# A change to a kernel

A Trainium2 kernel in raw Bass for eight cores. Each change is traced through the code before it is run; then its result is given, and at the end why.

## The inputs

From the reference program:

~~~python
D_MODEL = 2048
BATCH = 1
SEQ = 256
DEPTH = 1
DEC_BATCH = 8
DEC_SEQ = 4
PAST_LEN = 2048
PAGE_SIZE = 128
HEAD_DIM = 128
MLSTM_HEADS = 8
GDN_HEADS = 8
MLSTM_WIDTH = MLSTM_HEADS * HEAD_DIM
GDN_WIDTH = GDN_HEADS * HEAD_DIM
MIX_WIDTH = MLSTM_WIDTH + GDN_WIDTH
CONV_W = 4
N_META = 16
CHUNK = 64
D_FF = -(-8 * D_MODEL // (3 * 256)) * 256
EPS = 1e-6
IN_SIZES = (MLSTM_WIDTH,) * 4 + (MLSTM_HEADS,) * 2 + (GDN_WIDTH,) * 4 + (GDN_HEADS,) * 2
IN_COLS = sum(IN_SIZES)
kernel_name = "hymba_mlstm_gdn_decode_step"
_drawn_inputs = setup_inputs
def setup_inputs(seed: int = 0) -> dict:
    key = jax.random.key(seed)
    ks = jax.random.split(key, 32)
    f32 = jnp.float32
    nrm = lambda k, shape, s: jax.random.normal(k, shape, f32) * s
    gain = lambda k, shape: 1.0 + 0.05 * jax.random.normal(k, shape, f32)
    dt = jnp.exp(jax.random.uniform(ks[20], (DEPTH, GDN_HEADS), f32, np.log(1e-3), np.log(1e-1)))
    return {
        "x_prompt": nrm(ks[0], (BATCH, SEQ, D_MODEL), 1.0),
        "x_sample": nrm(ks[1], (DEC_BATCH, DEC_SEQ, D_MODEL), 1.0),
        "state_mlstm_C": nrm(ks[2], (DEPTH, DEC_BATCH, MLSTM_HEADS, HEAD_DIM, HEAD_DIM), 0.1),
        "state_mlstm_n": nrm(ks[3], (DEPTH, DEC_BATCH, MLSTM_HEADS, HEAD_DIM), 0.5),
        "state_mlstm_m": 2.0 + nrm(ks[4], (DEPTH, DEC_BATCH, MLSTM_HEADS), 1.0),
        "state_gdn_S": nrm(ks[5], (DEPTH, DEC_BATCH, GDN_HEADS, HEAD_DIM, HEAD_DIM), 0.05),
        "state_gdn_conv": nrm(ks[6], (DEPTH, DEC_BATCH, CONV_W - 1, 3 * GDN_WIDTH), 0.5),
        "meta_tokens": nrm(ks[7], (N_META, D_MODEL), 1.0),
        "norm_pre_mix": gain(ks[8], (DEPTH, D_MODEL)),
        "norm_post_mix": gain(ks[9], (DEPTH, D_MODEL)),
        "norm_pre_ffn": gain(ks[10], (DEPTH, D_MODEL)),
        "norm_post_ffn": gain(ks[11], (DEPTH, D_MODEL)),
        "w_in": nrm(ks[12], (DEPTH, D_MODEL, IN_COLS), D_MODEL ** -0.5),
        "mlstm_b_i": nrm(ks[13], (DEPTH, MLSTM_HEADS), 0.1),
        "mlstm_b_f": 3.0 + nrm(ks[14], (DEPTH, MLSTM_HEADS), 0.5),
        "mlstm_norm": gain(ks[15], (DEPTH, MLSTM_HEADS, HEAD_DIM)),
        "gdn_conv_w": nrm(ks[16], (DEPTH, CONV_W, 3 * GDN_WIDTH), CONV_W ** -0.5),
        "gdn_A_log": jnp.log(jax.random.uniform(ks[17], (DEPTH, GDN_HEADS), f32, 1.0, 16.0)),
        "gdn_dt_bias": jnp.log(jnp.expm1(dt)),
        "gdn_norm": gain(ks[18], (DEPTH, GDN_HEADS, HEAD_DIM)),
        "w_out": nrm(ks[19], (DEPTH, MIX_WIDTH, D_MODEL), MIX_WIDTH ** -0.5),
        "w_gate_up": nrm(ks[21], (DEPTH, D_MODEL, 2 * D_FF), D_MODEL ** -0.5),
        "w_down": nrm(ks[22], (DEPTH, D_FF, D_MODEL), D_FF ** -0.5),
    }
def setup_inputs(seed=0):
    import zlib
    import numpy as np
    out = dict(_drawn_inputs(seed))
    spreads = {}
    factors = {}
    for name, (base, spread) in spreads.items():
        noise = np.random.default_rng([zlib.crc32(name.encode()), seed]).standard_normal(out[name].shape)
        drawn = base * np.exp(spread * noise) if base else spread * noise
        out[name] = __import__('jax').numpy.asarray(drawn.astype(out[name].dtype))
    for name, factor in factors.items():
        out[name] = (out[name] * factor).astype(out[name].dtype)
    return out
~~~

## The kernel

This version passes the check below. Parts that the changes do not touch are left out, as marked.

~~~python
from contextlib import ExitStack
import numpy as np
import concourse.bass as bass
from concourse import mybir
F32 = mybir.dt.float32
F32R = mybir.dt.float32r
U8 = mybir.dt.uint8
ALU = mybir.AluOpType
ACT = mybir.ActivationFunctionType
CORES = 8
P = 128
D = 2048
KT = D // P
H = 8
DEC = 4
META, SEQ = 16, 256
NP = META + SEQ
OWN_P = SEQ // CORES
OWN = OWN_P + DEC
TAPS = 4
HALO = TAPS - 1
# ... lines 22 to 24 left out
TP = 3 * P
OWN0 = T - OWN
HQ = HALO + OWN
LO = 64
# ... lines 29 to 36 left out
DVE_LEVELS = 5
SQUARES = -(-T // 32) * 32
LEVELS = 7
# ... lines 40 to 45 stand in the diff
Y_SAMPLE = NP + HALO
B_GB, B_G, B_EG, B_E, B_R, B_IN = 0, T, T + OWN, T + 2 * OWN, T + 2 * OWN + 1, T + 3 * OWN + 1
B_W = B_IN + DEC
K_G, K_EG, K_E, K_R, K_IN = (x - B_G for x in (B_G, B_EG, B_E, B_R, B_IN))
GATE_COLS = 7
# ... lines 51 to 55 left out
def constant_tables():
# ... lines 57 to 59 left out
    cols = {"ident": np.eye(P), "ones": np.ones((P, P)), "mean": np.full((P, P), 1.0 / P)}
# ... lines 61 to 69 left out
    group = np.where(j < OWN_P, 0, np.where(j < OWN, 1, 2))
# ... lines 71 to 100 left out
_, CONST_AT, _, _, _ = constant_tables()
CONST_W = max(b for _, b in CONST_AT.values())
class Steps:
    def __init__(self, sem, names):
        self.sem, self.names, self.done = sem, names.split(), 0
    def at(self, it, name):
        return it * len(self.names) + self.names.index(name) + 1
    def step(self, name):
        assert self.names[self.done % len(self.names)] == name, (name, self.names[self.done % len(self.names)])
        self.done += 1
        return self.sem, 1
def need(eng, *steps):
    for c, it, name in steps:
        if it >= 0:
            eng.wait_ge(c.sem, c.at(it, name))
U_OUT = 8 * H
U_FF = U_OUT + KT
FF_ORDER = [("gu", 0, i) for i in range(8)]
# ... lines 119 to 126 left out
LAST_W = 2048 // LAST_PARTS
UNITS = U_FF + len(FF_ORDER)
OUT_ORDER = [x for h in range(H) for x in (h, H + h)]
# ... lines 130 to 136 stand in the diff
    return u >= U_OUT or u % 8 <= T3
def places(early, late, extra=()):
    where, before, last = [], [], [-1] * early
    turn = list(range(early))
    for u in range(UNITS):
        if u == U_OUT + early:
# ... lines 143 to 151 left out
        last[s] = u
    return where, before
MIX_AT = U_FF + RAW_SLOTS + LATE_RAW
STATES_AT = (MIX_AT + 1, MIX_AT + 2)
RAW_PLACES = RAW_SLOTS + LATE_RAW + 1 + len(STATES_AT)
RAW_AT, RAW_BEFORE = places(RAW_SLOTS, LATE_RAW, (MIX_AT,) + STATES_AT)
RAW_USE = [RAW_AT[:u + 1].count(RAW_AT[u]) for u in range(UNITS)]
HI_AHEAD = HI_SLOTS
SPLIT = [u for u in range(UNITS) if is_split(u)]
# ... lines 161 to 179 stand in the diff
    for x in order:
        if isinstance(x, int):
            n += x
# ... lines 183 to 187 left out
def build_layer(nc, A, O):
    with ExitStack() as ctx:
        def sb(name, shape, dt=F32, c=ctx):
            return c.enter_context(nc.sbuf_tensor(name, shape, dt))
        def sem(name):
            return ctx.enter_context(nc.semaphore(name))
        raw_w = ExitStack()
        raw = [sb(f"raw{i}", [P, 2048], F32, raw_w) for i in range(RAW_SLOTS)]
        raw_w.close()
        wlo = [sb(f"wlo{i}", [P, 2048], F32R) for i in range(RAW_SLOTS)]
        whi = [sb(f"whi{i}", [P, 2048], F32R) for i in range(HI_SLOTS)]
# ... lines 199 to 210 left out
        head_sel = sb("head_sel", [H, H, P], F32, early)
# ... lines 212 to 220 left out
        mix = sb("mix", [P, KT, LO + OWN], F32R)
        cst = sb("cst", [P, CONST_W])
        joins = sb("joins", [P, 2 * LEVELS, T // 2], U8)
        norms = sb("norms", [P, 4 * KT + 2 * H])
# ... lines 225 to 241 left out
        cols = sb("cols", [P, 3, GATE_COLS, H])
        rows_b = sb("rows_b", [H, B_W])
        m_out = sb("m_out", [H, 2])
        def C(name, rows=P):
            a, b = CONST_AT[name]
            return cst[0:rows, a:b]
        ident, ones, mean = C("ident"), C("ones"), C("mean")
# ... lines 249 to 263 left out
        kn, qn, qeg = l_("kn", [P, TP]), l_("qn", [P, OWN]), l_("qeg", [P, OWN])
        dec, dec_own = l_("dec", [P, T]), l_("dec_own", [P, OWN])
        nat, pb, tinv, uinv = (l_(n, [P, TP]) for n in ("nat", "pb", "tinv", "uinv"))
        kh_tok = l_("kh_tok", [P, 4, P])
        vb_tok, wv = l_("vb_tok", [P, 3, P]), l_("wv", [P, 3, P])
        chunk = l_("chunk", [P, 2, P])
        bct = l_("bct", [P, B_W - B_G])
        osq, g_mix, gates_zo, g_gate = l_("osq", [P, OWN]), l_("g_mix", [P, OWN]), l_("gates_zo", [P, 2, OWN]), l_("g_gate", [P, OWN])
# ... lines 272 to 274 left out
        hm, hsq, m_mix = l_("hm", [P, P]), l_("hsq", [P, P]), l_("m_mix", [P, OWN])
# ... lines 276 to 308 left out
        mp = sb("mp", [H, 1])
        m8 = sb("m8", [H, 1])
        a_neg = sb("a_neg", [H, 1])
# ... lines 312 to 318 stand in the diff
        stored, states_out, y_stored, ffn_pads = sem("stored"), sem("states_out"), sem("y_stored"), sem("ffn_pads")
        a_pool = Steps(sem("a_pool"), "eps upad sq0 sq1 once zst zcs pads")
        a_act = Steps(sem("a_act"), "sq2 sq3 uo ln r rc0 rc1 ea abs exp ln1 bexp iexp em eg end wl kh")
        a_dve = Steps(sem("a_dve"), "xn0 xn1 xn2 xn3 ulo gates z0 z1 z2 z3 li0 li1 yf0 yf1 yf2 an lf lb sp lfv lgv bsc gsc c t8 mx ng msc rown it wlp wls ngg kh0 kh1 kh2 kh3"
                      + " gb gown egi nb bc mo joins cols")
        a_pe = Steps(sem("a_pe"), "gates ss rc sel cols")
        ev = Steps(sem("ev"), "t tqq tqs tqz tqm")
        kv = Steps(sem("kv"), "gk gv mk mv")
        n_pe = Steps(sem("n_pe"), "tq")
        n_pool = Steps(sem("n_pool"), "padq pad save saveq samp sampq")
        n_conv = Steps(sem("n_conv"), " ".join(f"c{c}{i}" for c in "qkv" for i in range(TAPS)))
        n_dve = Steps(sem("n_dve"), "kp ks qp qs vp vs")
        n_act = Steps(sem("n_act"), "k1 k2 k3 esq v1 v2 v3")
        lvs = range(1, LEVELS)
        g_pe = Steps(sem("g_pe"), names_in(ROUND, False))
        g_act = Steps(sem("g_act"), "ln rs decx deco z1 z2 z3 vb0 vb1 vb2 osq oln ors mixhi")
        g_dve = Steps(sem("g_dve"), "bct e0 e1 e2 eo kn qn qeg nat qkd u0 t0 p1 t1 u1 kh0 kh1 p2 t2 u2 kh2 kh3 p3 t3 u3 p4 t4 u4 gate p5 t5 u5 p6 u6"
                      " w0 s1 x1 w1 s2 x2 w2 ss sp omul omix mixlo")
        g_pool = Steps(sem("g_pool"), "ui")
        m_pe = Steps(sem("m_pe"), names_in(ROUND, True))
        m_act = Steps(sem("m_act"), "exp v01 v2 absd hsq ln rs mixhi")
        m_dve = Steps(sem("m_dve"), "e0 e1 e2 kw0 kw1 kw2 kw3 pm qi dmax drec h hr cp cn mix mixlo")
        o_act = Steps(sem("o_act"), "rows0 rows2 sq0 sq1 ln r uhi sqx ln2 r2")
        o_dve = Steps(sem("o_dve"), "rows1 rows3 sum zw zr x1 uw ulo sum2 sum3")
        o_pe = Steps(sem("o_pe"), "sel0 sel1 sel2 sel3 ss ss2")
        f_act = Steps(sem("f_act"), "g e l s hi")
        f_dve = Steps(sem("f_dve"), "u a h lo")
        f_pe = Steps(sem("f_pe"), "sel")
        e_act = Steps(sem("e_act"), "rows0 rows2 sq0 sq1 ln r")
        e_dve = Steps(sem("e_dve"), "rows1 rows3 sum zw zr y")
# ... lines 349 to 355 stand in the diff
        def arrival(u, n):
            return (last_in[n], 16) if u == UNITS - 1 else (raw_in[RAW_AT[u]], 16 * RAW_USE[u])
        def split_hi(act, u):
            if HI_BEFORE[u] >= 0:
                act.wait_ge(unit_done, HI_BEFORE[u] + 1)
# ... lines 361 to 384 stand in the diff
            return wlo[RAW_AT[u]][:, a:b]
        def halves(buf, lv, odd, a, n):
            return buf[:, a:a + n].rearrange("p (b two s) -> p b two s", two=2, s=1 << lv)[:, :, odd, :]
# ... lines 388 to 402 left out
        def _(sp):
# ... lines 404 to 406 left out
            for u in range(UNITS):
# ... lines 408 to 413 left out
                if RAW_BEFORE[u] >= 0:
                    sp.wait_ge(unit_done, RAW_BEFORE[u] + 1)
# ... lines 416 to 422 left out
                for n, (a, b) in enumerate(parts_of(u)):
                    sp.dma_start(raw[RAW_AT[u]][:, a:b], src[:, a:b]).then_inc(arrival(u, n)[0], 16)
# ... lines 425 to 438 left out
        def _(pool):
            pool.memset(eps_c[:, 0:1], EPS)
            pool.memset(r_own[:, :], 0.0)
            pool.memset(eps_c[:, 1:2], 1.0).then_inc(*a_pool.step("eps"))
            pool.memset(u_own[:, :, HQ:LO].bitcast(F32), 0.0).then_inc(*a_pool.step("upad"))
            for q in (0, 1):
                need(pool, (a_dve, 0, f"xn{q}"))
                pool.tensor_tensor(four(x_t, q), four(x_t, q), four(x_t, q), ALU.mult).then_inc(*a_pool.step(f"sq{q}"))
            need(pool, (a_pe, 0, "ss"))
            pool.memset(mix[:, :, OWN:LO].bitcast(F32), 0.0).then_inc(*a_pool.step("once"))
            pool.memset(stage[:, :, 0:HALO], 0.0).then_inc(*a_pool.step("zst"))
            pool.memset(cs[:, :, 0:FRONT], 0.0).then_inc(*a_pool.step("zcs"))
            pool.memset(km[:, 0:FRONT], 0.0)
            pool.memset(km[:, T:TP], 0.0)
            pool.memset(vm[:, 0:FRONT], 0.0).then_inc(*a_pool.step("pads"))
# ... lines 454 to 464 left out
            def identities(h):
                need(pool, (g_pe, h - 1, "w2"))
                pool.tensor_tensor(uinv[:, 0:T], C("ident3"), C("ident3"), ALU.mult).then_inc(*g_pool.step("ui"))
# ... lines 468 to 479 left out
            for h in range(H):
                last_rows(h)
                if h:
                    store_states(h - 1)
# ... lines 484 to 492 stand in the diff
            pool.memset(sums2[:, OWN:LO], 0.0)
# ... lines 494 to 500 stand in the diff
                                                         engine=mybir.EngineType.Activation))
            act.dma_start(norms[:, :], A["norms"]).then_inc(norms_in, 16)
            act.dma_start(cst[:, :], A["table"]).then_inc(const_in, 16)
            def runner(own, it):
                def s(name, out, in_, fn, *needs, dep=True, **kw):
                    need(act, *needs)
                    if dep and own.done:
                        act.wait_ge(own.sem, own.done)
# ... lines 509 to 522 left out
            def own_rows(h):
                act.wait_ge(unit_done, 8 * h + T3 + 1)
                need(act, (n_pe, h - 1, "tq"), (a_act, 0, "rc1"))
                runner(ev, h)("t", q_rows[:, :], psum[0:LO + HQ, 2, :], ACT.Copy, dep=False, scale=r_own[0:LO + HQ, :])
            def own_columns(h):
                s = runner(ev, h)
                t = psum[:, 2, 0:4 * HQ].rearrange("p (q t) -> p q t", q=4)
                need(act, (n_pe, h, "tq"), (n_conv, h - 1, "cq3"), (n_pool, h - 1, "sampq"))
                s("tqq", stage_q[:, 0:HALO + OWN_P], t[:, 0, 0:HALO + OWN_P], ACT.Copy, dep=False)
                s("tqs", stage_q[:, 2 * HALO + OWN_P:], t[:, 0, HALO + OWN_P:HQ], ACT.Copy, dep=False)
                need(act, (g_dve, h - 2, "gate"), (m_dve, h - 2, "qi"), (m_pe, h - 2, "num"))
                s("tqz", zo[:, h % 2, :, :], t[:, 1::2, HALO:HQ], ACT.Copy, dep=False)
                s("tqm", qm[:, h % 2, :], t[:, 2, HALO:HQ], ACT.Copy, dep=False, scale=QS)
            def swish(h, c):
                s = runner(n_act, h)
                at = slice(0, YW) if c == "v" else slice(YW, Y_ALL)
                part = lambda t: t[:, :, :].rearrange("p c n -> p (c n)")[:, at]
                s(c + "1", part(sg), part(y), ACT.Exp, (n_conv, h, "cq3"), (n_conv, h, f"c{c}3"), scale=-1.0)
                s(c + "2", part(sg), part(sg), ACT.Ln, bias=one)
                s(c + "3", part(sg), part(sg), ACT.Exp, scale=-1.0)
            def squares_kq(h):
                runner(n_act, h)("esq", sq[:, :], cs[:, 0, :], ACT.Square, (n_dve, h, "qs"), (g_dve, h - 1, "qn"))
# ... lines 545 to 549 left out
            a("bexp", beta[:, 0, :], yf[:, 2, :], ACT.Exp, (a_dve, 0, "lb"))
            own_rows(0)
            a("iexp", rows_b[:, B_IN:B_W], rows_b[:, B_IN:B_W], ACT.Exp, (a_dve, 0, "it"))
            a("em", col_src[:, 6, OWN0:T], m_row[:, OWN0:T], ACT.Exp, (a_dve, 0, "msc"), scale=-1.0)
            a("eg", beta[:, 1, :], g_row[:, :], ACT.Exp, (a_dve, 0, "gsc"))
            a("end", rows_b[:, B_E:B_E + 1], g_row[:, 2 * P - 1:2 * P], ACT.Exp)
# ... lines 556 to 577 stand in the diff
                        todo.pop(0)[1]()
                return go
            for h in range(H):
# ... lines 581 to 583 left out
                b4, b5, b6, b7 = (psum[:, n, :] for n in range(4, 8))
# ... lines 585 to 617 left out
            def half(t, n):
                return t[:, 8 * n:8 * n + 8, :]
            def squares_of_rows(s, rows_at, at, pe_steps):
                for n in (0, 2):
                    if rows_at:
                        act.wait_ge(unit_done, UNITS + n)
# ... lines 624 to 628 left out
            act.wait_ge(unit_done, U_FF)
# ... lines 630 to 637 left out
            for i, (kind, g, j) in enumerate(FF_ORDER):
# ... lines 639 to 644 left out
                if kind == "gu" and j == 7:
                    act.wait_ge(unit_done, u + 1)
# ... lines 647 to 650 left out
                if i in HIDDEN_AT:
# ... lines 652 to 657 left out
                    if gg >= 2:
                        act.wait_ge(unit_done, down_done(gg - 2))
# ... lines 660 to 665 left out
        def _(pe):
            def mm(out, a, b, start=True, stop=True):
                return pe.matmul(out, a, b, start=start, stop=stop, skip_group_check=True)
# ... lines 669 to 688 left out
            def unit_part(h, part):
                i = next(i for i in range(8) if part < DONE[i])
                n, at = 8 * h + i, part - (DONE[i - 1] if i else 0)
                if i <= T3:
                    if at == 0:
                        pe.wait_ge(*lo_of(n))
                    if i == T0 and at == 0:
                        need(pe, (ev, h - 1, "tqm"), (a_dve, 0, "ulo"), (a_act, 0, "uo"), (a_pool, 0, "upad"))
                    for j in (2 * at, 2 * at + 1):
                        k = 4 * (i - T0) + j
                        ins = own_tokens(2, u_own[:, k, :], HQ, n, 512 * j, k == 0, k == KT - 1)
                    if at == 1:
                        ins.then_inc(unit_done, 1)
                    return
                bank = 0 if i in (GK, MK) else 1
                if at == 0:
                    pe.wait_ge(*arrival(n, 0))
                    need(pe, *{GK: [(kv, h - 1, "mk")], GV: [(kv, h - 1, "mv")], MK: [(kv, h, "gk")], MV: [(kv, h, "gv")]}[i])
                for k in (2 * at, 2 * at + 1):
                    ins = all_tokens(psum[:, bank, 0:TU], raw[RAW_AT[n]][:, k * P:k * P + P], k, k == 0, k == KT - 1)
                if at == 7:
                    ins.then_inc(unit_done, 1)
            def transpose_own(h):
                need(pe, (ev, h, "t"))
                for q in range(4):
                    ins = mm(psum[:, 2, q * HQ:q * HQ + HQ], q_rows[:, q * P:q * P + P], C("sel", LO + HQ))
                ins.then_inc(*n_pe.step("tq"))
            def out_part(x, bank):
                u = U_OUT + x
# ... lines 718 to 726 stand in the diff
            for part in range(DONE[T0]):
                unit_part(0, part)
            need(pe, (a_act, 0, "r"))
            for at in (0, LO):
                ins = mm(psum[at:at + HQ, 3, TU:TU + 1], r_all[0:1, TU - HQ:TU], ones[0:1, 0:1])
            ins.then_inc(*a_pe.step("rc"))
            need(pe, (a_dve, 0, "gates"), (a_act, 0, "rc1"))
# ... lines 734 to 740 stand in the diff
            def token_columns():
                need(pe, (a_dve, 0, "bc"), (a_act, 0, "kh"))
                for t in range(3):
                    for q in range(GATE_COLS):
                        c0 = (t * GATE_COLS + q) * H
# ... lines 746 to 752 stand in the diff
                S_in = states[:, h, CN:CNS]
                def ss():
# ... lines 755 to 777 stand in the diff
                        need(pe, (g_dve, h, f"t{lv - 1}"))
                        if lv == LEVELS - 1:
                            for _, s0, n in extents(lv):
                                m = s0 + n // 2
                                ins = mm(b4[n // 2:n, s0 // 2:m - s0 // 2], nat[0:n // 2, m:s0 + n], tinv[0:n // 2, s0:m])
# ... lines 783 to 803 left out
                def w0():
                    need(pe, (g_act, h, "vb2"), (g_dve, h, f"u{LEVELS - 1}"))
                    mm(b5[:, 0:P], uinv[:, 0:P], vb_tok[:, 0, :]).then_inc(*g_pe.step("w0"))
                def s1():
                    need(pe, (g_dve, h, "w0"))
                    mm(b6[:, 0:P], kh_tok[:, 0, :], wv[:, 0, :]).then_inc(*g_pe.step("s1"))
                def x1():
                    need(pe, (g_dve, h, "s1"))
                    mm(b4[:, 0:P], kn[:, P:2 * P], chunk[:, 0, :]).then_inc(*g_pe.step("x1"))
                def w1():
                    need(pe, (g_dve, h, "x1"))
                    mm(b5[:, P:2 * P], uinv[:, P:2 * P], vb_tok[:, 1, :]).then_inc(*g_pe.step("w1"))
                def s2():
                    need(pe, (g_dve, h, "w1"))
                    mm(b6[:, P:2 * P], kh_tok[:, 1, :], wv[:, 1, :]).then_inc(*g_pe.step("s2"))
                def x2():
# ... lines 820 to 822 left out
                    mm(b4[OWN_P:OWN, 0:P], kn[:, OWN0 + OWN_P:T], S_in).then_inc(*g_pe.step("x2"))
                def w2():
                    need(pe, (g_dve, h, "x2"))
                    mm(b5[0:OWN, 2 * P:3 * P], uinv[0:OWN, 2 * P:T], vb_tok[0:OWN, 2, :]).then_inc(*g_pe.step("w2"))
                def o():
# ... lines 828 to 830 left out
                    mm(b4[:, a:a + OWN_P], chunk[:, 1, :], qeg[:, 0:OWN_P], False, False)
                    mm(b4[:, a + OWN_P:a + OWN], S_in, qeg[:, OWN_P:OWN], False, True).then_inc(*g_pe.step("o"))
                def st():
                    mm(b6[:, 2 * P:3 * P], kh_tok[0:OWN, 2, :], wv[0:OWN, 2, :])
                    mm(b6[:, 3 * P:4 * P], kh_tok[0:OWN, 3, :], wv[0:OWN, 2, :]).then_inc(*g_pe.step("st"))
                def ms():
# ... lines 837 to 843 stand in the diff
                def m_sc():
                    need(pe, (ev, h, "tqm"))
                    for t in range(3):
                        ins = mm(b7[0:TILE[t][2], TP + t * OWN:TP + t * OWN + OWN], km[:, tokens(t)], qm[:, h % 2, :])
                    ins.then_inc(*m_pe.step("sc"))
                def m_trv():
# ... lines 850 to 852 left out
                    ins.then_inc(*m_pe.step("trv"))
                def m_num():
                    need(pe, (m_act, h, "v2"), (m_dve, h, "qi"))
                    pe.wait_ge(states_in, 16)
                    for t, _, n in TILE:
                        mm(b7[0:OWN, 0:CN], sc_p[0:n, t, :], v_tok[0:n, t, :], t == 0, False)
                    mm(b7[OWN_P:OWN, 0:CN], qi[:, :], states[:, h, 0:CN], False, True).then_inc(*m_pe.step("num"))
                def m_st():
                    need(pe, (m_dve, h, "h"))
                    for t, _, n in TILE:
                        mm(b7[:, 0:CN], kw[0:n, t, :], v_tok[0:n, t, :], t == 0, t == 2)
# ... lines 864 to 870 stand in the diff
                    steps[f"p{lv}"], steps[f"q{lv}"] = p(lv), q(lv)
                return steps
            for h in range(H):
                last = h == H - 1
                steps, part = round_steps(h), 0
                for x in ROUNDS[h]:
# ... lines 877 to 892 stand in the diff
                    out_part(x, bank)
            def to_channels(bank, counter, act_rows, dve_rows):
                for n in range(4):
                    need(pe, (dve_rows if n % 2 else act_rows, 0, f"rows{n}"))
                    for k in range(4 * n, 4 * n + 4):
                        ins = mm(psum[:, bank + k // 8, (k % 8) * OWN:(k % 8) * OWN + OWN], y_rows[:, k * P:k * P + P], C("sel", LO + OWN)[:, 0:OWN])
                    ins.then_inc(*counter.step(f"sel{n}"))
            def mean_square(bank, counter, name):
                mm(psum[:, bank, 0:OWN], mean, sums[:, :]).then_inc(*counter.step(name))
# ... lines 902 to 912 left out
            for i, (kind, g, j) in enumerate(FF_ORDER):
# ... lines 914 to 922 left out
                else:
                    if j == 0:
                        need(pe, (f_dve, g, "lo"))
                    for n in range(4):
                        if n and u == UNITS - 1:
                            ins.then_inc(unit_done, 1)
                            lo, count = lo_of(u)
                            pe.wait_ge(lo, count + n)
                        ins = own_tokens(4 + n, h_st[:, g % 2, j, :], OWN, u, 512 * n, g == 0 and j == 0, g == FG - 1 and j == 3)
                ins.then_inc(unit_done, 1)
                if i == 1:
                    need(pe, (o_dve, 0, "sum3"))
                    mm(psum[0:LO + OWN, 6, 0:1], sums2[:, :], mean[:, 0:1]).then_inc(*o_pe.step("ss2"))
# ... lines 936 to 941 left out
        def _(dve):
            copy, tt, ts, stt = dve.tensor_copy, dve.tensor_tensor, dve.tensor_scalar, dve.scalar_tensor_tensor
            def runner(own, it):
                def s(name, op, *args, dep=True, **kw):
                    if dep and own.done:
                        dve.wait_ge(own.sem, own.done)
# ... lines 948 to 952 left out
            for q in range(4):
# ... lines 954 to 956 left out
                ins.then_inc(*a_dve.step(f"xn{q}"))
# ... lines 958 to 987 left out
            s0 = slice(T - DEC, T - DEC + 1)
# ... lines 989 to 1009 left out
            def take(h, i):
                dve.wait_ge(unit_done, 8 * h + i + 1)
                s = runner(kv, h)
                if i == GK or i == GV:
                    need(dve, (n_pool, h - 1, "samp"), (a_pool, 0, "zst"))
                    c = i - GK
                    tt(stage[:, c, HALO:HALO + NP], psum[:, c, 0:NP], r_all[:, 0:NP], ALU.mult)
                    s("gk" if i == GK else "gv", tt, stage[:, c, SAMPLE_AT:], psum[:, c, NP:TU], r_all[:, NP:TU], ALU.mult, dep=False)
                elif i == MK:
                    need(dve, (m_pe, h - 1, "sc"), (a_pool, 0, "pads"))
                    s("mk", tt, km[:, FRONT:T], psum[:, 0, 0:TU], r_all[:, :], ALU.mult, dep=False)
                else:
                    need(dve, (m_pe, h - 1, "trv"))
                    s("mv", tt, vm[:, FRONT:T], psum[:, 1, 0:TU], r_all[:, :], ALU.mult, dep=False)
            def convolve(h, c, taps):
                s = runner(n_conv, h)
                ch = "qkv".index(c)
                if c == "q":
                    need(dve, (ev, h, "tqs"), (n_pool, h, "padq"))
                    src, dst, n = stage_q, y[:, Y_OF["q"], 0:HQ], HQ
                else:
                    need(dve, (kv, h, "g" + c), (n_pool, h, "pad"))
                    src, dst, n = stage[:, ch - 1], y[:, Y_OF[c], :], YW
                for i in taps:
                    at = (i * 3 + ch) * H + h
                    w = convw[:, at:at + 1]
                    if i == 0:
                        s(f"c{c}0", ts, dst, src[:, 0:n], w, None, ALU.mult)
                    else:
                        s(f"c{c}{i}", stt, dst, src[:, i:i + n], w, dst, ALU.mult, ALU.add)
# ... lines 1040 to 1045 stand in the diff
                s(c + "s", tt, cs[:, ch, T - DEC:T], y[:, yc, Y_SAMPLE:], sg[:, yc, Y_SAMPLE:], ALU.mult, dep=False)
                if c == "k":
                    yq = Y_OF["q"]
                    s("qp", tt, cs[:, 0, T:T + OWN_P], y[:, yq, 0:OWN_P], sg[:, yq, 0:OWN_P], ALU.mult, dep=False)
                    s("qs", tt, cs[:, 0, T + OWN_P:T + OWN], y[:, yq, OWN_P + HALO:HQ], sg[:, yq, OWN_P + HALO:HQ], ALU.mult, dep=False)
# ... lines 1051 to 1074 stand in the diff
                        todo.pop(0)[1]()
# ... lines 1076 to 1082 stand in the diff
                kept = lambda k, n=OWN: bct[:, k:k + n]
                cap_own = lambda t: C("cap_own")[:, t * OWN:t * OWN + OWN]
                group = lambda n: C("group", OWN)[:, n:n + 1]
                if h == 0:
                    need(dve, (a_pe, 0, "cols"))
# ... lines 1088 to 1096 stand in the diff
                g("kn", tt, kn[:, 0:T], cs[:, 0, 0:T], sq[:, 0:T], ALU.mult, dep=False)
                g("qn", stt, qn[:, :], cs[:, 0, T:T + OWN], QS, sq[:, T:T + OWN], ALU.mult, ALU.mult, dep=False)
                g("qeg", tt, qeg[:, :], qn[:, :], kept(K_EG), ALU.mult)
# ... lines 1100 to 1119 left out
                def evacuate(lv):
# ... lines 1121 to 1123 left out
                    g(f"p{lv}", copy, halves(pb, lv, 0, 0, w), blocks(b4[:, 0:w // 2], lv), dep=False)
                evacuate(1)
                go(before["q1"])
                need(dve, (g_pe, h, "q1"))
# ... lines 1128 to 1140 stand in the diff
                join(3)
                need(dve, (m_pe, h, "sc"), (m_act, h, "exp"))
                for t in range(2):
                    m(f"kw{t}", ts, kw[:, t, :], b7[:, t * P:t * P + P], col(t, 1), None, ALU.mult, dep=False)
# ... lines 1145 to 1194 left out
                need(dve, (m_pe, h, "st"))
                m("cp", copy, p_states[:, h, 0:CN], b7[:, 0:CN], dep=False)
                m("cn", stt, states[:, h, 0:CN], states[:, h, 0:CN], kept(K_IN + DEC - 1, 1), b7[:, CN:2 * CN], ALU.mult, ALU.add, dep=False)
                go(before["ms"])
                need(dve, (g_act, h, "ors"))
# ... lines 1200 to 1206 stand in the diff
                need(dve, (m_act, h, "mixhi"))
                m("mixlo", tt, mix[:, h, LO:LO + OWN], m_mix[:, :], mix[:, h, 0:OWN].bitcast(F32), ALU.subtract, dep=False)
                go(99)
            def sum_squares(s, name, out):
                s(name, dve.tensor_reduce, out, zsq[:, :, :].rearrange("p k t -> p t k"), mybir.AxisListType.X, ALU.add, dep=False)
            o = runner(o_dve, 0)
            dve.wait_ge(unit_done, U_FF)
# ... lines 1214 to 1231 left out
            for i, (kind, g, j) in enumerate(FF_ORDER):
                u = U_FF + i
                if kind == "gu" and j == 7:
                    dve.wait_ge(unit_done, u + 1)
# ... lines 1236 to 1238 left out
                if i in HIDDEN_AT:
                    gg = HIDDEN_AT[i]
                    s = runner(f_dve, gg)
                    by_j = lambda b: psum[:, b, 0:4 * OWN].rearrange("p (j t) -> p j t", j=4)
                    need(dve, (f_act, gg, "s"))
                    s("a", tt, fa[:, :, :], fe[:, :, :], by_j(2), ALU.mult)
# ... lines 1245 to 1251 stand in the diff
                dve.wait_ge(unit_done, UNITS + n)
                e(f"rows{n}", copy, y_rows[:, 512 * n:512 * n + 512], psum[0:LO + OWN, 4 + n, :], dep=False)
            need(dve, (e_act, 0, "sq1"))
# ... lines 1255 to 1262 left out
def lay_out(inputs):
    g = lambda name: np.asarray(inputs[name])
    table, _, joins, scan, head_sel = constant_tables()
# ... lines 1266 to 1268 left out
    for h in range(H):
        c = lambda base: by_tiles(w[:, base + h * P:base + h * P + P])
        mq, mk, mv, mo = (c(i * W1) for i in range(4))
# ... lines 1272 to 1293 left out
    for core in range(CORES):
# ... lines 1295 to 1306 left out
def put_together(results):
    y = [r["y_t"].transpose(1, 0, 2).reshape(D, OWN).T for r in results]
    C = lambda s: s[:, :, 0:P].transpose(1, 0, 2)
    n = lambda s: s[:, :, P].T
    S = lambda s: s[:, :, CN:].transpose(1, 0, 2)
    conv = lambda c: c.transpose(3, 1, 2, 0).reshape(HALO, 3 * W1)
    last = results[-1]
# ... lines 1314 to 1329 left out
~~~

## The check

Each version is built for the chip and then run in the instruction-level simulator with its race detector on. The run must end, and the outputs must be finite and agree with the reference within bounds. A version can fail by a data race, a semaphore race, a deadlock, NaN or inf, wrong values, a read of memory that it has not written, or a refusal by the build. The simulator fills memory that was never written with NaN and refuses most reads of bytes that still belong to an earlier tile. The race detector takes semaphore waits and drains, with what follows from them, as order. Queue order serves between TensorE's matmuls and transposes, except in the row-tile case below; on another engine it does not order a compute instruction's write after an earlier compute instruction's read, whatever the distance. It also counts as data races, when nothing orders them, two engines on one PSUM bank and 32-partition quadrant, reads included; two matmuls from different row tiles of one tiling mode into one bank and quadrant; and two Pool instructions in which different Q7 cores both read or both write the same 16 partitions, the cores being counted from each operand's start partition. A wait on an engine's compute instruction covers its earlier compute instructions. Most reads of SBUF or PSUM bytes last written under another tensor's name are refused, padding included.

## Change 1, to the kernel above

~~~diff
--- before.py
+++ after.py
@@ -40,6 +40,7 @@
 TILE = [(0, 0, P), (1, P, P), (2, 2 * P, OWN)]
 CN = P + 1
 CNS = CN + P
+TRO = 300
 STAGE_W = HALO + NP + HALO + DEC
 SAMPLE_AT = HALO + NP + HALO
 YW = STAGE_W - HALO
@@ -130,7 +131,6 @@
 T0, T3, GK, GV, MK, MV = 0, 3, 4, 5, 6, 7
 DONE = [2, 4, 6, 8, 16, 24, 32, 40]
 TQ_AT = 10
-OWN_ROUND = DONE[MV] - DONE[GV]
 RAW_SLOTS, HI_SLOTS = 8, 4
 LATE_RAW = 3
 def is_split(u):
@@ -161,19 +161,12 @@
 HI_COUNT = {u: n + 1 for n, u in enumerate(SPLIT)}
 HI_AT = {u: n % HI_SLOTS for n, u in enumerate(SPLIT)}
 HI_BEFORE = {u: SPLIT[n - HI_SLOTS] if n >= HI_SLOTS else -1 for n, u in enumerate(SPLIT)}
-def lo_by_pool(u):
-    return u == UNITS - 4 or U_OUT <= u < U_OUT + KT - 2 and (u - U_OUT) % 3 != 1
-LO_COUNT = {}
-_n = {True: 0, False: 0}
-for _u in SPLIT:
-    _n[lo_by_pool(_u)] += 1
-    LO_COUNT[_u] = _n[lo_by_pool(_u)]
-POOL_PIECES = 4
+LO_COUNT = HI_COUNT
 ROUND = ["bc", "ss", 2, "kk", "trk", 2, "p1", 1, "q1", 2, "p2", 1, "q2", 3, "p3", 1, "q3", "trv", "m_trk", "m_sc", 2,
          "p4", 1, "q4", 3, "p5", 1, "q5", "m_trv", 2, "p6", 1, "q6", "m_num", 2,
          "w0", 1, "s1", 1, "x1", 2, "w1", 1, "s2", 1, "x2", 2, "w2", 1, "o", "st", "m_st", 2, "ms", "m_tro", 99]
 FIRST_ROUND = ["cols"] + ROUND
-LAST_ROUND = [2 * x if isinstance(x, int) and n > ROUND.index("q4") else x for n, x in enumerate(ROUND)]
+LAST_ROUND = [x + (x + 1) // 2 if isinstance(x, int) else x for x in ROUND]
 ROUNDS = [FIRST_ROUND] + [ROUND] * (H - 2) + [LAST_ROUND]
 def parts_before(order):
     n, found = 0, {}
@@ -312,7 +305,7 @@
         psum = ctx.enter_context(nc.psum_tensor("psum", [P, 8, 512], F32))
         raw_in = [sem(f"raw_in{i}") for i in range(RAW_PLACES)]
         last_in = [sem(f"last_in{i}") for i in range(LAST_PARTS)]
-        hi_done, lo_pool, lo_dve, unit_done = sem("hi_done"), sem("lo_pool"), sem("lo_dve"), sem("unit_done")
+        hi_done, lo_done, unit_done = sem("hi_done"), sem("lo_done"), sem("unit_done")
         x_in = [sem(f"x_in{i}") for i in range(4)]
         norms_in, const_in, small_in, joins_in, gates_in, states_in, x_own_in = (sem(n) for n in (
             "norms_in", "const_in", "small_in", "joins_in", "gates_in", "states_in", "x_own_in"))
@@ -349,7 +342,7 @@
         e_pe = Steps(sem("e_pe"), "sel0 sel1 sel2 sel3 ss")
         block = ctx.enter_context(nc.Block())
         def lo_of(u):
-            return (lo_pool if lo_by_pool(u) else lo_dve), LO_COUNT[u]
+            return lo_done, LO_COUNT[u]
         def parts_of(u):
             w = LAST_W if u == UNITS - 1 else 2048
             return [(a, a + w) for a in range(0, 2048, w)]
@@ -361,24 +354,17 @@
             for n, (a, b) in enumerate(parts_of(u)):
                 act.wait_ge(*arrival(u, n))
                 act.activation(whi[HI_AT[u]][:, a:b], raw[RAW_AT[u]][:, a:b], ACT.Copy).then_inc(hi_done, 1)
-        def split_lo_pool(pool, u):
-            pool.wait_ge(hi_done, HI_COUNT[u])
-            w = 2048 // POOL_PIECES
-            for a in range(0, 2048, w):
-                ins = pool.tensor_tensor(wlo[RAW_AT[u]][:, a:a + w], raw[RAW_AT[u]][:, a:a + w], whi[HI_AT[u]][:, a:a + w].bitcast(F32),
-                                         ALU.subtract)
-            ins.then_inc(lo_pool, 1)
         def split_lo(eng, u):
             for n, (a, b) in enumerate(parts_of(u)):
                 eng.wait_ge(hi_done, HI_COUNT[u] + n)
                 eng.tensor_tensor(wlo[RAW_AT[u]][:, a:b], raw[RAW_AT[u]][:, a:b], whi[HI_AT[u]][:, a:b].bitcast(F32),
-                                  ALU.subtract).then_inc(lo_dve, 1)
+                                  ALU.subtract).then_inc(lo_done, 1)
         def split_half(dve, u, half):
             dve.wait_ge(hi_done, HI_COUNT[u])
             at = slice(1024 * half, 1024 * half + 1024)
             ins = dve.tensor_tensor(wlo[RAW_AT[u]][:, at], raw[RAW_AT[u]][:, at], whi[HI_AT[u]][:, at].bitcast(F32), ALU.subtract)
             if half:
-                ins.then_inc(lo_dve, 1)
+                ins.then_inc(lo_done, 1)
         def w_hi(u, a, b):
             return whi[HI_AT[u]][:, a:b]
         def w_lo(u, a, b):
@@ -484,9 +470,6 @@
                 if h + 1 < H:
                     cached_rows(h + 1)
                     identities(h + 1)
-            for u in range(U_OUT, U_FF):
-                if lo_by_pool(u):
-                    split_lo_pool(pool, u)
             need(pool, (g_dve, H - 1, "mixlo"), (m_dve, H - 1, "mixlo"), (g_act, H - 1, "mixhi"), (m_act, H - 1, "mixhi"))
             store_states(H - 1)
             pool.memset(u2[:, :, OWN:LO].bitcast(F32), 0.0)
@@ -494,7 +477,6 @@
             pool.memset(h_st[:, :, :, OWN:LO].bitcast(F32), 0.0).then_inc(ffn_pads, 1)
             need(pool, (n_pool, H - 1, "sampq"))
             pool.dma_start(O["conv"], conv_out[:, :, :, :]).then_inc(stored, 16)
-            split_lo_pool(pool, UNITS - 4)
         @block.scalar
         def _(act):
             act.add_instruction(mybir.InstLoadActFuncSet(name=nc.get_next_instruction_name(), act_func_set_id=EXP_LN_SET,
@@ -556,22 +538,22 @@
             a("wl", col_src[:, 1, 0:T], col_src[:, 1, 0:T], ACT.Exp, (a_dve, 0, "wls"))
             a("kh", col_src[:, 5, 0:T], col_src[:, 5, 0:T], ACT.Exp, (a_dve, 0, "kh3"))
             own_columns(0)
+            split_hi(act, 8)
+            split_hi(act, 9)
             swish(0, "k")
             squares_kq(0)
+            split_hi(act, 10)
+            swish(0, "v")
+            split_hi(act, 11)
             def filling(h):
                 hi = lambda g, i: (lambda: split_hi(act, 8 * g + i))
-                todo = [(5, lambda: swish(h, "v"))]
-                if h == 0:
-                    todo += [(0, hi(1, 0))]
+                todo = []
                 if h + 1 < H:
-                    todo += [(1, hi(h + 1, 1)), (2, hi(h + 1, 2)), (6, hi(h + 1, 3)), (DONE[T3] + OWN_ROUND, lambda: own_rows(h + 1)),
-                             (OWN_ROUND + TQ_AT + 1, lambda: own_columns(h + 1)), (36, lambda: swish(h + 1, "k")),
-                             (99, lambda: squares_kq(h + 1))]
-                if h + 2 < H:
-                    todo += [(25, hi(h + 2, 0))]
-                if h + 1 == H:
-                    todo += [(2 + 4 * x, lambda x=x: split_hi(act, U_OUT + x)) for x in range(HI_AHEAD)]
-                    todo += [(OWN_ROUND + 4 * i + 4, lambda i=i: split_hi(act, U_OUT + i + HI_AHEAD)) for i in range(KT - 2)]
+                    todo += [(6, hi(h + 2, 0)), (9, hi(h + 2, 1)), (21, hi(h + 2, 2)), (27, hi(h + 2, 3)), (DONE[T3], lambda: own_rows(h + 1)),
+                             (TQ_AT + 1, lambda: own_columns(h + 1)), (20, lambda: swish(h + 1, "k")), (24, lambda: squares_kq(h + 1)),
+                             (28, lambda: swish(h + 1, "v"))]
+                else:
+                    todo += [(4 * x - 12, lambda x=x: split_hi(act, U_OUT + x)) for x in range(HI_AHEAD, KT + 2)]
                 todo.sort(key=lambda x: x[0])
                 def go(n):
                     while todo and todo[0][0] <= n:
@@ -718,9 +700,7 @@
                 if bank == 0:
                     pe.wait_ge(*lo_of(u))
                 h = x // 2
-                need(pe, (g_dve, h, "mixlo"), (m_dve, h, "mixlo"), (kv, H - 1, "mv"), (a_pool, 0, "once"))
-                if bank == 3:
-                    need(pe, (g_dve, H - 1, "kh3"))
+                need(pe, (g_dve, h, "mixlo"), (m_dve, h, "mixlo"), (kv, H - 1, "mv"), (ev, H - 1, "tqm"), (a_pool, 0, "once"))
                 ins = own_tokens(bank, mix[:, OUT_ORDER[x], :], OWN, u, 512 * bank, x == 0, x == KT - 1)
                 if bank == 3:
                     ins.then_inc(unit_done, 1)
@@ -734,7 +714,7 @@
             for q in range(4):
                 ins = mm(psum[0:H, 3 + q, 0:TU], ident[0:4 * H, q * H:q * H + H], gates[:, :])
             ins.then_inc(*a_pe.step("sel"))
-            for part in range(DONE[T0], DONE[GV]):
+            for part in range(DONE[T0], DONE[MV]):
                 if part == TQ_AT:
                     transpose_own(0)
                 unit_part(0, part)
@@ -746,7 +726,7 @@
                         ins = mm(psum[:, 7, c0:c0 + H], col_src[:, q, t * P:t * P + P], ident[0:H, 0:H])
                 ins.then_inc(*a_pe.step("cols"))
             def round_steps(h):
-                b3, b4, b5, b6, b7 = (psum[:, n, :] for n in range(3, 8))
+                b4, b5, b6, b7 = (psum[:, n, :] for n in range(4, 8))
                 PT, UT = 0, T // 2
                 tile = lambda t: slice(t * P, t * P + P)
                 tokens = lambda t: slice(t * P, t * P + TILE[t][2])
@@ -755,23 +735,23 @@
                     need(pe, (n_act, h, "esq"), (g_dve, h - 1, "omul"), (a_dve, 0, "cols"))
                     mm(b4[:, 0:T + OWN], ones, sq[:, :]).then_inc(*g_pe.step("ss"))
                 def bc():
-                    need(pe, (g_dve, h - 1, "kh3"), (a_dve, 0, "egi"), (a_act, 0, "kh"))
+                    need(pe, (g_dve, h - 1, "w2"), (a_dve, 0, "egi"), (a_act, 0, "kh"))
                     pe.wait_ge(small_in, 16 * SMALL)
-                    mm(b3[:, 0:B_W], head_sel[:, h, :], rows_b[:, :]).then_inc(*g_pe.step("bc"))
+                    mm(b5[:, 0:B_W], head_sel[:, h, :], rows_b[:, :]).then_inc(*g_pe.step("bc"))
                 def kk():
                     need(pe, (g_dve, h, "qn"))
                     for t, s0, n in TILE:
                         mm(b4[0:n, s0:s0 + n], kn[:, tokens(t)], kn[:, s0:s0 + n])
                     mm(b4[0:OWN, T:T + OWN], kn[:, tokens(2)], qn[:, :]).then_inc(*g_pe.step("kk"))
                 def trv():
-                    need(pe, (n_dve, h, "vs"), (m_dve, h - 1, "mix"))
+                    need(pe, (n_dve, h, "vs"), (g_dve, h, "kh3"))
                     for t, s0, n in TILE:
                         ins = pe.transpose(b5[0:n, tile(t)], cs[:, 1, s0:s0 + n], ident)
                     ins.then_inc(*g_pe.step("trv"))
                 def trk():
                     need(pe, (g_dve, h, "kn"), (g_dve, h, "eo"))
                     for t, s0, n in TILE:
-                        ins = pe.transpose(b3[0:n, tile(t)], kn[:, s0:s0 + n], ident)
+                        ins = pe.transpose(b5[0:n, tile(t)], kn[:, s0:s0 + n], ident)
                     ins.then_inc(*g_pe.step("trk"))
                 def p(lv):
                     def go():
@@ -837,7 +817,7 @@
                     need(pe, (g_act, h, "osq"))
                     mm(b4[:, P + 2 * OWN:P + 3 * OWN], mean, osq[:, :]).then_inc(*g_pe.step("ms"))
                 def m_trk():
-                    need(pe, (kv, h, "mk"), (m_dve, h - 1, "cn"), (a_dve, 0, "cols"))
+                    need(pe, (kv, h, "mk"), (m_dve, h - 1, "mix"), (a_dve, 0, "cols"))
                     for t, s0, n in TILE:
                         ins = pe.transpose(b7[0:n, tile(t)], km[:, s0:s0 + n], ident)
                     ins.then_inc(*m_pe.step("trk"))
@@ -864,7 +844,7 @@
                     mm(b7[:, CN:2 * CN], kw[0:OWN, 3, :], v_tok[0:OWN, 2, :]).then_inc(*m_pe.step("st"))
                 def m_tro():
                     need(pe, (m_dve, h, "hr"))
-                    pe.transpose(b5[:, 0:OWN], hm[0:OWN, :], ident[0:OWN, 0:OWN]).then_inc(*m_pe.step("tro"))
+                    pe.transpose(b7[:, TRO:TRO + OWN], hm[0:OWN, :], ident[0:OWN, 0:OWN]).then_inc(*m_pe.step("tro"))
                 steps = dict(cols=token_columns, ss=ss, bc=bc, kk=kk, trv=trv, trk=trk, w0=w0, s1=s1, x1=x1, w1=w1, s2=s2, x2=x2, w2=w2, o=o, st=st, ms=ms,
                              m_trk=m_trk, m_sc=m_sc, m_trv=m_trv, m_num=m_num, m_st=m_st, m_tro=m_tro)
                 for lv in lvs:
@@ -877,16 +857,13 @@
                     if not isinstance(x, int):
                         steps[x]()
                         continue
-                    for part in range(part, min(part + x, OWN_ROUND + 4 * (KT - 2) if last else DONE[MV])):
-                        n = part - OWN_ROUND
-                        if n < 0:
-                            unit_part(h, DONE[GV] + part)
-                        elif last:
-                            out_part(n // 4, n % 4)
+                    for part in range(part, min(part + x, 4 * (KT - 2) if last else DONE[MV])):
+                        if last:
+                            out_part(part // 4, part % 4)
                         else:
-                            if n == TQ_AT:
+                            if part == TQ_AT:
                                 transpose_own(h + 1)
-                            unit_part(h + 1, n)
+                            unit_part(h + 1, part)
                         part += 1
             for x in (KT - 2, KT - 1):
                 for bank in range(4):
@@ -1040,6 +1017,8 @@
             def silu(h, c):
                 s = runner(n_dve, h)
                 need(dve, (n_act, h, c + "3"))
+                if c == "v":
+                    need(dve, (g_pe, h - 1, "trv"))
                 ch = "kv".index(c)
                 yc = Y_OF[c]
                 s(c + "p", tt, cs[:, ch, FRONT:FRONT + NP], y[:, yc, 0:NP], sg[:, yc, 0:NP], ALU.mult, dep=False)
@@ -1051,24 +1030,30 @@
             convolve(0, "q", range(TAPS))
             take(0, GK)
             convolve(0, "k", range(TAPS))
+            split_lo(dve, 8)
+            take(0, GV)
             silu(0, "k")
+            split_lo(dve, 9)
+            convolve(0, "v", range(TAPS))
+            split_lo(dve, 10)
+            take(0, MK)
+            silu(0, "v")
+            split_lo(dve, 11)
+            take(0, MV)
             def filling(h):
                 lo = lambda g, i, half: (lambda: split_half(dve, 8 * g + i, half))
                 conv = lambda g, c, taps: (lambda: convolve(g, c, taps))
-                todo = [(0, lambda: take(h, GV)), (4, conv(h, "v", (0, 1))), (5, conv(h, "v", (2, 3))), (11, lambda: take(h, MK)),
-                        (11, lambda: silu(h, "v")), (18, lambda: take(h, MV))]
-                if h == 0:
-                    todo += [(2, lo(1, 0, 0)), (2, lo(1, 0, 1))]
+                todo = []
                 if h + 1 < H:
-                    todo += [(7, lo(h + 1, 1, 0)), (8, lo(h + 1, 1, 1)), (12, lo(h + 1, 2, 0)), (15, lo(h + 1, 2, 1)),
-                             (19, lo(h + 1, 3, 0)), (21, lo(h + 1, 3, 1)), (30, conv(h + 1, "q", range(TAPS))),
-                             (32, lambda: take(h + 1, GK)), (33, conv(h + 1, "k", (0, 1))), (34, conv(h + 1, "k", (2, 3))),
-                             (99, lambda: silu(h + 1, "k"))]
-                if h + 2 < H:
-                    todo += [(28, lo(h + 2, 0, 0)), (29, lo(h + 2, 0, 1))]
-                if h + 1 == H:
-                    todo += [(max(OWN_ROUND, OWN_ROUND + 4 * (x - HI_AHEAD) + 5), lambda x=x: split_lo(dve, U_OUT + x))
-                            for x in range(KT + 2) if not lo_by_pool(U_OUT + x)]
+                    todo += [(8, lo(h + 2, 0, 0)), (10, lo(h + 2, 0, 1)), (11, lo(h + 2, 1, 0)), (13, lo(h + 2, 1, 1)),
+                             (22, lo(h + 2, 2, 0)), (24, lo(h + 2, 2, 1)), (31, lo(h + 2, 3, 0)), (34, lo(h + 2, 3, 1)),
+                             (14, conv(h + 1, "q", range(TAPS))), (17, lambda: take(h + 1, GK)), (18, conv(h + 1, "k", (0, 1))),
+                             (19, conv(h + 1, "k", (2, 3))), (23, lambda: silu(h + 1, "k")), (25, lambda: take(h + 1, GV)),
+                             (26, conv(h + 1, "v", (0, 1))), (27, conv(h + 1, "v", (2, 3))), (30, lambda: silu(h + 1, "v")),
+                             (33, lambda: take(h + 1, MK)), (99, lambda: take(h + 1, MV))]
+                else:
+                    todo += [(4 * x - 11 + 2 * half, lambda x=x, half=half: split_half(dve, U_OUT + x, half))
+                             for x in range(HI_AHEAD, KT + 2) for half in range(2)]
                 todo.sort(key=lambda x: x[0])
                 def go(n):
                     while todo and todo[0][0] <= n:
@@ -1076,7 +1061,7 @@
                 return go
             for h in range(H):
                 go, before = filling(h), parts_before(ROUNDS[h])
-                b3, b4, b6, b7 = (psum[:, n, :] for n in (3, 4, 6, 7))
+                b4, b5, b6, b7 = (psum[:, n, :] for n in (4, 5, 6, 7))
                 g, m = runner(g_dve, h), runner(m_dve, h)
                 PT, UT = 0, T // 2
                 col = lambda t, q, rows=P: cols[0:rows, t, q, h:h + 1]
@@ -1088,9 +1073,9 @@
                     a("cols", copy, cols[:, :, :, :].rearrange("p t q h -> p (t q h)"), psum[:, 7, 0:3 * GATE_COLS * H])
                     need(dve, (a_dve, 0, "cols"))
                 need(dve, (g_pe, h, "bc"))
-                g("bct", copy, bct[:, :], b3[:, B_G:B_W], dep=False)
+                g("bct", copy, bct[:, :], b5[:, B_G:B_W], dep=False)
                 for t, s0, n in TILE:
-                    g(f"e{t}", stt, dec[:, s0:s0 + n], b3[:, s0:s0 + n], col(t, 2), C("cap_strict")[:, s0:s0 + n], ALU.add, ALU.min, dep=False)
+                    g(f"e{t}", stt, dec[:, s0:s0 + n], b5[:, s0:s0 + n], col(t, 2), C("cap_strict")[:, s0:s0 + n], ALU.add, ALU.min, dep=False)
                 g("eo", stt, dec_own[:, :], kept(K_G), col(2, 2), cap_own(2), ALU.add, ALU.min)
                 go(before["ss"])
                 need(dve, (g_act, h, "rs"), (g_pool, h, "ui"))
@@ -1128,13 +1113,13 @@
                 join(1)
                 need(dve, (g_pe, h, "trk"))
                 for t in range(2):
-                    g(f"kh{t}", ts, kh_tok[:, t, :], b3[:, t * P:t * P + P], col(t, 5), None, ALU.mult, dep=False)
+                    g(f"kh{t}", ts, kh_tok[:, t, :], b5[:, t * P:t * P + P], col(t, 5), None, ALU.mult, dep=False)
                 evacuate(2)
                 go(before["q2"])
                 need(dve, (g_pe, h, "q2"))
                 join(2)
                 for t in (2, 3):
-                    g(f"kh{t}", ts, kh_tok[0:OWN, t, :], b3[0:OWN, 2 * P:3 * P], col(2, 5, OWN), group(t - 2), ALU.mult, ALU.mult, dep=False)
+                    g(f"kh{t}", ts, kh_tok[0:OWN, t, :], b5[0:OWN, 2 * P:3 * P], col(2, 5, OWN), group(t - 2), ALU.mult, ALU.mult, dep=False)
                 evacuate(3)
                 go(before["q3"])
                 need(dve, (g_pe, h, "q3"))
@@ -1200,7 +1185,7 @@
                 g("omul", stt, g_mix[:, :], b4[:, P + OWN:P + 2 * OWN], norms[:, 4 * KT + H + h:4 * KT + H + h + 1], osq[:, :], ALU.mult, ALU.mult, dep=False)
                 g("omix", tt, g_mix[:, :], g_mix[:, :], g_gate[:, :], ALU.mult)
                 need(dve, (m_pe, h, "tro"))
-                m("mix", stt, m_mix[:, :], psum[:, 5, 0:OWN], norms[:, 4 * KT + h:4 * KT + h + 1], gates_zo[:, 1, :], ALU.mult, ALU.mult, dep=False)
+                m("mix", stt, m_mix[:, :], b7[:, TRO:TRO + OWN], norms[:, 4 * KT + h:4 * KT + h + 1], gates_zo[:, 1, :], ALU.mult, ALU.mult, dep=False)
                 go(before["m_tro"] + 4)
                 need(dve, (g_act, h, "mixhi"))
                 g("mixlo", tt, mix[:, H + h, LO:LO + OWN], g_mix[:, :], mix[:, H + h, 0:OWN].bitcast(F32), ALU.subtract, dep=False)
@@ -1245,7 +1230,7 @@
                     s("h", tt, fh[:, :, :], fa[:, :, :], by_j(3), ALU.mult)
                     need(dve, (f_act, gg, "hi"))
                     s("lo", tt, h_st[:, gg % 2, :, LO:LO + OWN], fh[:, :, :], h_st[:, gg % 2, :, 0:OWN].bitcast(F32), ALU.subtract)
-                if u + HI_AHEAD < UNITS and not lo_by_pool(u + HI_AHEAD):
+                if u + HI_AHEAD < UNITS:
                     split_lo(dve, u + HI_AHEAD)
             e = runner(e_dve, 0)
             for n in (1, 3):
~~~

### Trace

1. The diff in order.
   - It adds `TRO = 300` and drops `OWN_ROUND`.
   - It removes `lo_by_pool` and sets `LO_COUNT = HI_COUNT`. One semaphore `lo_done` replaces `lo_pool` and `lo_dve`.
   - `LAST_ROUND` scales every part count by about 1.5.
   - The Pool split function and its calls go.
   - The ScalarE prologue and `filling` get new places for the splits, `swish` and `own_rows`.
   - `out_part` needs `ev tqm` and loses the `kh3` need.
   - The PE prologue runs to `DONE[MV]`, and rounds run only units of head h+1.
   - `bc` and `trk` move from bank 3 to bank 5. `trv` waits on `kh3`, and `bc` on the previous `w2`.
   - `m_trk` waits on the previous `mix` instead of `cn`.
   - `m_tro` writes `b7[:, TRO:TRO + OWN]` instead of bank 5, and the DVE `mix` reads it there.
   - The DVE prologue and `filling` are rescheduled, and the FFN loop splits every unit on DVE.

2. Split coverage. Is a unit skipped or split twice? The prologue splits 8 to 11. `filling(0)` splits 16 to 19, and `filling(3)` splits 40 to 43. `filling(6)` has h + 2 = 8, giving 64 to 67, which are `U_OUT` to `U_OUT + 3`. `filling(7)` covers x = 4 to 17, so 68 to 81. The old code also ended at `U_OUT + 17`. The places of 82 and 83 are left out. `UNITS - 4`, formerly Pool's, is now met by `if u + HI_AHEAD < UNITS`. The order is that of `SPLIT`, so the counts match.

3. Can `lo_done` be met by the wrong increment? All increments come from DVE in `SPLIT` order. `split_half` increments on its second half, and a wait on an engine's compute instruction covers its earlier compute instructions. The last unit increments once per part, and PE waits for `count + n`. This closes.

4. Do the `whi` slots stall? Unit 16 has `HI_BEFORE` 8, so it waits for `unit_done` 9, which PE gives after part 2 of round 0. It is placed at 6. Unit 17 needs unit 9, done at part 4, and is placed at 9. Unit 68 needs unit 64, done at part 4 of the last round, and is placed at 4. Unit 81 needs unit 77, done at part 56, and is placed at 56. No cycle forms.

5. Prologue cycles. PE part 24 waits on `gk`, and part 32 on `gv`. DVE takes GK after `convolve(0, "q")`, whose source comes from `transpose_own(0)` at part 10. DVE `split_lo` 8 and 9 follow ScalarE `split_hi` 8 and 9, which stand before `swish(0, "k")`. `split_lo(10)` follows `silu(0, "k")`, which supplies the `qs` that `squares_kq` wants before `split_hi(10)`. `silu(0, "v")` follows the v convolution that `swish(0, "v")` wants. Each wait has a source issued earlier.

6. Step order in the named counters. For h+1, `filling` gives q at 14, GK at 17, k taps at 18 and 19, `silu` k at 23, GV at 25, v taps at 26 and 27, `silu` v at 30, MK at 33 and MV at 99. ScalarE gives k, `esq`, v at 20, 24 and 28. This agrees with the names in `n_conv`, `n_dve`, `kv` and `n_act`, so the assert in `step` holds.

7. Buffers written a round early. `silu(h+1, "v")` writes `cs[:, 1]`, and its new need on `(g_pe, h, "trv")` guards the transpose that reads it. `take(h+1, MK)` writes `km` after `(m_pe, h, "sc")`, which follows `m_trk` on PE. `take(h+1, MV)` waits for `(m_pe, h, "trv")`. `squares_kq(h+1)` waits for `qn` of h. These close.

8. Bank 5. `bc` writes it after the previous `w2` evacuation. DVE reads it for `bct`, `e0` to `e2`, and `trk` waits for `eo`, the next step. `kh0` to `kh3` read bank 5; `trv` waits for `kh3`. `w0` waits for `vb2`. No old reader is left when PE writes.

9. Banks 0 to 3 in the last round. `out_part` waits for `mv` and `tqm` of head 7, which cover banks 0 to 2. Bank 3 no longer holds `bc` or `trk`, and its early gate readers precede those waits. x reaches 13, so `x // 2` is at most 6 and those mixes exist.

10. Bank 7 and `m_tro`. Columns 300 to 335 miss `m_st`'s columns 0 to 257 and fit the bank. But who else is in the bank? After `m_st`, DVE runs `need(dve, (m_pe, h, "st"))`, then `cp` from `b7[:, 0:CN]` and `cn` reading `b7[:, CN:2 * CN]`, on all partitions. The transpose writes all 128 partitions of the same bank. Its only direct wait is `need(pe, (m_dve, h, "hr"))`. The `m_dve` order is `h hr cp cn mix mixlo`, so `hr` says nothing of `cp` or `cn`.

11. Does something between order it? PE issues `m_st`, two parts, `ms`, `m_tro`. The part counts before `m_st` sum to 33, so the two parts are 33 and 34, inside MV (32 to 39). `unit_part` waits only at `at == 0`, part 32, for `arrival` and `gv` of h+1, which DVE takes at 25, before `cp`. Parts 33 and 34 wait for nothing. `ms` waits for `(g_act, h, "osq")`, a square of the gated-delta output. The ScalarE line of `osq` is left out; no printed line makes it wait on `cn`.

12. Does the later wait help? `m_trk` of h+1 waits for `mix` of h, which covers `cn`, but that guards the next round only. In the old code the transpose went to bank 5, so `hr` sufficed for it. Now PE may write bank 7 while DVE reads it. The Trainium skill's PSUM page says that two engines on one bank and quadrant collide even at disjoint columns. In round 0 this is already open.

13. Weighing. Semaphore counts, slots, step order and bank 5 close. The remaining fault is the bank 7 pair: the `m_tro` write against the `cp` and `cn` reads, unordered on printed lines from head 0 on. The left-out `osq` needs are the one place that could still order them. The forecast is a PSUM bank conflict reported as a data race.

Verdict before the run: it fails with a data race (chance of passing: 24 in 100).

### Result

The version failed with a data race.

~~~text
PsumBankConflict: PSUM bank conflict (core 0): DVE READ(psum) and the earlier PE WRITE(psum) both use PSUM bank 7, partitions 0-31, and nothing orders them: the earlier instruction is PE instruction #327 and engine DVE is only synchronized with PE instructions through #321.
Prior Instruction I-2580 :  PE Matmult wait:S[m_dve]>=13 out=[dt.float32@psum_set+3884:[[4096, 128], [1, 36]]] in=[dt.float32@cst_set:[[1117, 36], [1, 36]], dt.float32@hm_set:[[128, 36], [1, 128]]] start_tensor_calc=True stop_tensor_calc=True is_transpose=True tile_size=(64, 128) tile_position=(0, 0)  update:S[m_pe]++1
Current Instruction I-6464 : DVE TensorCopy wait:S[m_pe]>=5 out=[dt.float32@p_states_set:[[2056, 128], [1, 129]]] in=[dt.float32@psum_set+3584:[[4096, 128], [1, 129]]]  update:S[m_dve]++1
~~~

## Trying a fix

Steps 10 to 12 found this fault. PE #327, waiting only for `m_dve` 13 (`hr` of head 0), is `m_tro`'s write at bank 7 column 300; the DVE read is `cp`, ordered after `m_pe` 5 (`st`, #321). `m_tro` must wait for `cn`, count 15, which covers both reads.

~~~diff
--- before.py
+++ after.py
@@ -844,5 +844,5 @@
                     mm(b7[:, CN:2 * CN], kw[0:OWN, 3, :], v_tok[0:OWN, 2, :]).then_inc(*m_pe.step("st"))
                 def m_tro():
-                    need(pe, (m_dve, h, "hr"))
+                    need(pe, (m_dve, h, "cn"))
                     pe.transpose(b7[:, TRO:TRO + OWN], hm[0:OWN, :], ident[0:OWN, 0:OWN]).then_inc(*m_pe.step("tro"))
                 steps = dict(cols=token_columns, ss=ss, bc=bc, kk=kk, trv=trv, trk=trk, w0=w0, s1=s1, x1=x1, w1=w1, s2=s2, x2=x2, w2=w2, o=o, st=st, ms=ms,
~~~

`cn` follows `hr` and `cp` on DVE, so the stronger wait still covers `hm` and now both bank 7 reads. `cn` itself waits for `st`, which PE issues before `m_tro`, and DVE waits for `tro` only afterwards, so no cycle forms. No count or space changes. The remaining risk is a second race in the moved bank 5 steps or the rescheduled fillings that this report hid; the printed waits there look complete. Chance of passing: 86 in 100.

The patched version passed the check.

The run confirms that waiting for `cn` orders the bank 7 accesses and that neither a second race nor a deadlock was behind the report; the patched version was not run on a chip. The patch cures the fault and keeps the transpose in bank 7. It gives up the overlap of `m_tro` with `cp` and `cn`, which the shared bank does not allow; the TensorE instructions queued behind `m_tro` wait with it.

## Why change 1 failed

The rule is the check's and the PSUM page's: two engines on one bank and quadrant need an order, at disjoint columns too. Before the change `m_tro` wrote bank 5, and `m_trk` of the next head waited for `cn` before touching bank 7. That page measures a TensorE write beside a VectorE read as `PSUM_COLLISION`, status 1004, with reads mostly wrong. A chip run whose accesses overlap would be harmed.

The trace in hindsight. Steps 10 to 12 decided it: bank 7, the `hr` wait, and `cp` and `cn` behind it. Step 11 rested on the left-out `osq` line; the message settles that doubt, since it reports nothing that orders the two accesses. The splits, the `lo_done` counts, bank 5 and the early `cs`, `km` and `vm` writes, closed in steps 2 to 9, are supported by the patched version, which changes only the one wait.

To carry over. When a matmul or transpose output moves to another PSUM bank, list every other engine's reads and writes in the bank's 32-partition quadrants that it touches, whatever their columns, and check that a wait, direct or through other instructions, orders each of them before or after the new write.
